# A change to a kernel

A Trainium2 kernel in raw Bass. Each change is traced through the code before it is run; then its result is given, and at the end why.

## The inputs

From the reference program:

~~~python
D_MODEL = 1024
BATCH = 1
SEQ = 256
DEPTH = 1
CHUNK = 64
Q_BLOCK = 128
EPS = 1e-6
SB_HEADS = 8
SB_HEAD_DIM = 64
SB_WIDTH = SB_HEADS * SB_HEAD_DIM
MLA_HEADS = 8
MLA_NOPE_DIM = 64
MLA_ROPE_DIM = 32
MLA_QK_DIM = MLA_NOPE_DIM + MLA_ROPE_DIM
MLA_V_DIM = 64
MLA_Q_LORA = 384
MLA_KV_LORA = 256
MLA_WIDTH = MLA_HEADS * MLA_V_DIM
ROPE_THETA = 10000.0
IN_COLS = (SB_WIDTH, SB_WIDTH, SB_WIDTH,
           MLA_Q_LORA, MLA_KV_LORA, MLA_ROPE_DIM,
           D_MODEL, D_MODEL)
IN_WIDTH = sum(IN_COLS)
IN_SPLITS = tuple(int(c) for c in np.cumsum(IN_COLS)[:-1])
N_EXPERTS = 32
TOP_K = 4
D_FF = 1024
SWIGLU_LIMIT = 7.0
SWIGLU_ALPHA = 1.702
EXPERT_BLOCK = 256
kernel_name = "hybrid_stickbreak_mla_moe_block"
_drawn_inputs = setup_inputs
def setup_inputs(seed: int = 0) -> dict:
    key = jax.random.key(seed)
    ks = jax.random.split(key, 22)
    def dense(k, shape, fan_in):
        return jax.random.normal(k, shape, jnp.float32) * (fan_in ** -0.5)
    def gain(k, shape):
        return 1.0 + 0.05 * jax.random.normal(k, shape, jnp.float32)
    def small(k, shape):
        return 0.01 * jax.random.normal(k, shape, jnp.float32)
    offsets = jax.random.randint(ks[1], (BATCH, 1), 0, 1024, dtype=jnp.int32)
    positions = jnp.arange(SEQ, dtype=jnp.int32)[None, :] + offsets
    return {
        "x": jax.random.normal(ks[0], (BATCH, SEQ, D_MODEL), jnp.float32),
        "positions": positions,
        "g_mix": gain(ks[2], (DEPTH, D_MODEL)),
        "w_in": dense(ks[3], (DEPTH, D_MODEL, IN_WIDTH), D_MODEL),
        "g_cq": gain(ks[4], (DEPTH, MLA_Q_LORA)),
        "w_uq": dense(ks[5], (DEPTH, MLA_Q_LORA, MLA_HEADS * MLA_QK_DIM), MLA_Q_LORA),
        "g_ckv": gain(ks[6], (DEPTH, MLA_KV_LORA)),
        "w_ukv": dense(ks[7], (DEPTH, MLA_KV_LORA, MLA_HEADS * (MLA_NOPE_DIM + MLA_V_DIM)), MLA_KV_LORA),
        "g_qnorm": gain(ks[8], (DEPTH, MLA_QK_DIM)),
        "g_knorm": gain(ks[9], (DEPTH, MLA_QK_DIM)),
        "w_o_sb": dense(ks[10], (DEPTH, SB_WIDTH, D_MODEL), SB_WIDTH),
        "w_o_mla": dense(ks[11], (DEPTH, MLA_WIDTH, D_MODEL), MLA_WIDTH),
        "w_out": dense(ks[12], (DEPTH, D_MODEL, D_MODEL), D_MODEL),
        "g_ffn": gain(ks[13], (DEPTH, D_MODEL)),
        "w_router": dense(ks[14], (DEPTH, D_MODEL, N_EXPERTS), D_MODEL),
        "b_router": small(ks[15], (DEPTH, N_EXPERTS)),
        "w_up": dense(ks[16], (DEPTH, N_EXPERTS, D_MODEL, 2 * D_FF), D_MODEL),
        "b_up": small(ks[17], (DEPTH, N_EXPERTS, 2 * D_FF)),
        "w_down": dense(ks[18], (DEPTH, N_EXPERTS, D_FF, D_MODEL), D_FF),
        "b_down": small(ks[19], (DEPTH, N_EXPERTS, D_MODEL)),
    }
def setup_inputs(seed=0):
    import zlib
    import numpy as np
    out = dict(_drawn_inputs(seed))
    spreads = {}
    factors = {'g_qnorm': 3.212, 'g_knorm': 3.319, 'b_up': 8.0, 'b_down': 8.0}
    for name, (base, spread) in spreads.items():
        noise = np.random.default_rng([zlib.crc32(name.encode()), seed]).standard_normal(out[name].shape)
        drawn = base * np.exp(spread * noise) if base else spread * noise
        out[name] = __import__('jax').numpy.asarray(drawn.astype(out[name].dtype))
    for name, factor in factors.items():
        out[name] = (out[name] * factor).astype(out[name].dtype)
    return out
~~~

## The kernel

This version passes the check below. Parts that the changes do not touch are left out, as marked.

~~~python
from contextlib import ExitStack
import math
import numpy as np
from concourse import mybir
from concourse.bass import ds
ALU = mybir.AluOpType
ACT = mybir.ActivationFunctionType
AX = mybir.AxisListType
F32 = mybir.dt.float32
F32R = mybir.dt.float32r
I32 = mybir.dt.int32
P = 128
D = 1024
KD = D // P
SEQ = 256
NT = SEQ // P
EPS = 1e-6
HEADS = 8
DH = 64
# ... lines 20 to 22 left out
DQK = DH + ROPE
CQ, CKV = 384, 256
QT, KVT = CQ // P, CKV // P
# ... lines 26 to 28 left out
NE = 32
# ... lines 30 to 42 left out
CAP = 64
COLS = 64
ROUNDS = SEQ // CAP
MAX_EXTRA = SEQ * TOPK // CAP
RING = 6
# ... lines 48 to 58 left out
def encoder_block(nc, x, positions, g_mix, w_in, g_cq, w_uq, g_ckv, w_ukv, g_qnorm, g_knorm, w_o_sb,
                  w_o_mla, w_out, g_ffn, w_router, b_router, w_up, b_up, w_down, b_down, out):
    chunks = plan_chunks()
    NCH = len(chunks)
# ... lines 63 to 65 left out
    def sb(name, shape, dt=F32, stack=ctx):
        return stack.enter_context(nc.sbuf_tensor(name, shape, dt))
    def sem(name):
        return ctx.enter_context(nc.semaphore(name))
# ... lines 70 to 74 left out
        q.hi, q.lo = sem(tag + "_w_hi"), sem(tag + "_w_lo")
        q.w_used = sem(tag + "_w_used")
# ... lines 77 to 83 left out
        q.act_hi, q.act_lo = sem(tag + "_act_hi"), sem(tag + "_act_lo")
        q.summed = sem(tag + "_summed")
        return q
    with ctx:
        ps = ctx.enter_context(nc.psum_tensor("ps", [P, 8, 512], F32))
# ... lines 89 to 92 left out
        ident = sb("ident", [P, P])
        ones = sb("ones", [P, P])
        before = sb("before", [P, P])
        xin = sb("xin", [P, NT, D])
        hn = sb("hn", [P, NT, D])
# ... lines 98 to 100 left out
        rank_in = sb("rank_in", [P, NT, ROUNDS, NE])
        gate_w = sb("gate_w", [P, NT, NE])
# ... lines 103 to 105 left out
        var, inv, half_vy = sb("var", [P, 40]), sb("inv", [P, 40]), sb("half_vy", [P, 40])
        br_bc = sb("br_bc", [P, NE])
        def sa(name, shape, dt=F32):
            return sb(name, shape, dt, att)
        hT = sa("hT", [P, KD, SEQ])
# ... lines 111 to 127 left out
        gT = sa("gT", [P, KD + QT + KVT])
        gq_bc = sa("gq_bc", [P, DQK])
        gk_bc = sa("gk_bc", [P, DQK])
        inv_freq = sa("inv_freq", [P, HALF])
        pos_i = sa("pos_i", [P, NT], I32)
# ... lines 133 to 140 left out
        lg = sa("lg", [P, NT, NE + 4])
        marked = sa("marked", [P, NT, NE + 4])
        top = sa("top", [P, NT, 8])
        key = sa("key", [P, NT, 8])
        chosen = sa("chosen", [P, NT, NE])
        expl = sa("expl", [P, NT, NE])
        o_sb = q_mla[:, :, :, :].rearrange("p t h d -> p (t h d)")[:, 0:4 * SEQ].rearrange("p (j s) -> p j s", j=4)
        o_mla_sb = hn[:, 0, :].rearrange("p (j s) -> p j s", j=4)
        k_mla = hn[:, :, 0:HEADS * DQK].rearrange("p t (h d) -> p t h d", h=HEADS)
        gates_flat = gates[:, :, :, :].rearrange("p k a s -> p (k a) s")
# ... lines 151 to 157 stand in the diff
        actT = sb("actT", [P, 8, 2, COLS], F32R)
        gu_sb = sb("gu_sb", [P, 2, 1024])
        y_sb = sb("y_sb", [P, D])
# ... lines 161 to 167 left out
        gate_wT = sb("gate_wT", [NE, SEQ])
# ... lines 169 to 171 left out
        loaded = [sem(f"slot{s}_loaded") for s in range(SLOTS)]
        x_in = [sem(f"x_in{t}") for t in range(NT)]
        gains_in, small_in, gffn_in, out_done = sem("gains_in"), sem("small_in"), sem("gffn_in"), sem("out_done")
        consts = sem("consts")
        filled = sem("filled")
        emptied = [sem(f"bank{b}_emptied") for b in range(2)]
        dve_s, act_s = sem("dve_steps"), sem("act_steps")
        ssq_s, xhat_s, gt_ps, gt_s = sem("sumsq"), sem("xhat"), sem("gains_turned"), sem("gains_ready")
        lat_ss, lat_rs = sem("latent_sumsq"), sem("latent_rstd")
        red_s, cs_s = sem("angles_reduced"), sem("sincos")
        mla_q_s, mla_k_s = sem("mla_q_ready"), sem("mla_k_ready")
        turn_s = sem("qk_turned")
        turn_e = [sem(f"qk_bank{b}_emptied") for b in range(4)]
        z_s, bound_s, ln_s, sp_s, r_s, cap_s, a_s, av_s = (sem(n) for n in (
            "sb_scores", "sb_bounded", "sb_log", "sb_softplus", "sb_logweights", "sb_capped", "sb_weights", "sb_pv"))
        s_s, max_s, p_s, pn_s, pt_s, pte_s, mv_s = (sem(n) for n in (
            "mla_scores", "mla_max", "mla_exp", "mla_probs", "mla_probs_turned", "mla_probsT", "mla_pv"))
# ... lines 189 to 197 stand in the diff
        again = [sem(f"chunk{c}_again") for c in range(PER_EXPERT)]
        w_upv = w_up.rearrange("l e (k p) n -> (l e) p k n", p=P)
        w_downv = w_down.rearrange("l e (k p) n -> (l e) p k n", p=P)
        xv = x.rearrange("b (t p) d -> p (b t) d", p=P)
        ov = out.rearrange("b (t p) d -> p (b t) d", p=P)
        posv = positions.rearrange("b (t p) -> p (b t)", p=P)
# ... lines 204 to 238 left out
        FILL_X = 0
# ... lines 240 to 243 left out
        FILL_BUP = 29
        FILL_MIX = 30
        FILL_OUT = 38
# ... lines 247 to 253 stand in the diff
                    "gate": FILL_GATE + i, "bup": FILL_BUP, "osb": FILL_MIX + 4 * i + 3,
                    "omla": FILL_MIX + 4 * i + 3, "wout": FILL_OUT + i, "router": FILL_LOGIT,
                    }[name]
        def bank(n):
            return ps[:, n % 2, :]
# ... lines 259 to 266 left out
        PASSES = ("a", "b", "d")
        def expert_slot(kind, k, last=False):
            return (NCH + 4 * PASSES.index("a" if last else kind) + k) % SLOTS
        def load_chunk(sp, kind, k, e, s, signal):
            dst = slot[s][:, :].rearrange("p (k n) -> p k n", k=2)
            if kind == "d":
                src = w_downv[e, :, 2 * k:2 * k + 2, :]
            else:
                c0 = 1024 * (kind == "b")
                src = w_upv[e, :, 2 * k:2 * k + 2, c0:c0 + 1024]
            sp.dma_start(dst, src).then_inc(signal, 16)
        def split_hi(act, q, s, n, at, arrived, times):
            act.wait_ge(arrived, 16 * times)
            free(act, q.w_used, n - RING + 1, q.spare * RING)
            act.activation(w_hi[:, at, :], slot[s][:, :], ACT.Copy).then_inc(q.hi, 1)
        def split_lo(dve, q, s, n, at, arrived, times):
            dve.wait_ge(arrived, 16 * times)
            dve.wait_ge(q.hi, n + 1)
            dve.tensor_tensor(slot_lo[s][:, :], slot[s][:, :], w_hi[:, at, :].bitcast(F32),
                              ALU.subtract).then_inc(q.lo, 1)
# ... lines 287 to 290 left out
        def gather(pe, q, v, puts):
            pe.wait_ge(q.pick, v + 1)
            free(pe, q.ht_hi, v, q.spare)
            free(pe, q.ht_lo, v, q.spare)
            free(pe, q.putT, puts, q.spare)
            for k in range(KD):
                for t in range(NT):
                    mm = pe.matmul(ps[:, 2, COLS * k:COLS * k + COLS], hn[:, t, P * k:P * k + P], pick[:, t, :],
                                   start=t == 0, stop=t == NT - 1)
            mm.then_inc(q.gathered, 1)
        def product(pe, q, kind, v, first, at, pn, last=False):
# ... lines 302 to 308 left out
            for k in range(4):
# ... lines 310 to 322 left out
                mm.then_inc(q.w_used, 1)
        def turn_up(pe, q, half, v, pn):
            pe.wait_ge(q.p_read, pn + 1 + q.spare)
            free(pe, q.u, 2 * v + half, q.spare)
            for g in range(2):
                for j in range(4):
                    c0 = 2 * P * j + g
                    o = COLS * (4 * g + j)
                    mm = pe.matmul(ps[:, 3, o:o + COLS], gu_sb[:, half, c0:c0 + 2 * P - 1:2], fold[:, :],
                                   start=True, stop=True)
            mm.then_inc(q.gu_turned, 1)
        def turn_put(pe, q, v, gathers):
            pe.wait_ge(q.put, v + 1)
            pe.wait_ge(q.ht_hi, gathers + q.spare)
            pe.wait_ge(q.ht_lo, gathers + q.spare)
            free(pe, q.putT, v, q.spare)
# ... lines 339 to 352 stand in the diff
            act.activation(gu_sb[:, half, :], ps[:, 0:2, :].rearrange("p b n -> p (b n)"), ACT.Copy).then_inc(q.p_read, 1)
        def copy_down(act, q, v, last):
            act.wait_ge(q.w_used, last + q.spare * RING)
            free(act, q.summed, v, q.spare)
            act.activation(y_sb[:, :], ps[:, 0:2, :].rearrange("p b n -> p (b n)"), ACT.Copy).then_inc(q.p_read, 1)
        def copy_put(act, q, v):
            act.wait_ge(q.put_turned, v + 1 + q.spare)
            free(act, q.summed, v, q.spare)
            act.activation(putT[:, :], ps[:, 2, 0:SEQ], ACT.Copy).then_inc(q.putT, 1)
        def tokens_hi(act, q, v):
            act.wait_ge(q.gathered, v + 1 + q.spare)
            act.activation(hTs[:, :, 0, :], ps[:, 2, :].rearrange("p (k c) -> p k c", k=KD), ACT.Copy
                           ).then_inc(q.ht_hi, 1)
        def sigmoid(act, q, m):
            act.wait_ge(q.glu, m + 1)
            act.activation(sig[:, :, :], u[:, 0, :, :], ACT.Sigmoid, scale=ALPHA).then_inc(q.sig, 1)
        def act_hi(act, q, half, m):
            act.wait_ge(q.act, m + 1)
            act.activation(actT[:, 4 * half:4 * half + 4, 0, :], act32[:, :, :], ACT.Copy).then_inc(q.act_hi, 1)
        def build_pick(dve, q, v, column):
            free(dve, q.gathered, v, q.spare)
            for t in range(NT):
                ins = dve.tensor_scalar(pick[:, t, :], slot_no[:, 0, :], rank_v[:, t, ds(column, 1)], None, ALU.is_equal)
            ins.then_inc(q.pick, 1)
        def build_put(dve, q, v, column, e):
            free(dve, q.put_turned, v, q.spare)
            for t in range(NT):
                ins = dve.tensor_scalar(put[:, t, :, :], slot_no[:, :, :], rank_v[:, t, ds(column, 1)],
                                        gate_w[:, t, ds(e, 1)], ALU.is_equal, ALU.mult)
            ins.then_inc(q.put, 1)
        def tokens_lo(dve, q, v):
            dve.wait_ge(q.ht_hi, v + 1 + q.spare)
            dve.tensor_tensor(hTs[:, :, 1, :], ps[:, 2, :].rearrange("p (k c) -> p k c", k=KD),
                              hTs[:, :, 0, :].bitcast(F32), ALU.subtract).then_inc(q.ht_lo, 1)
        def gate_up(dve, q, half, m, e):
# ... lines 388 to 398 left out
        def times_sigmoid(dve, q, m):
            dve.wait_ge(q.sig, m + 1)
            dve.wait_ge(q.gated, m + 1)
            dve.tensor_tensor(act32[:, :, :], gated[:, :, :], sig[:, :, :], ALU.mult).then_inc(q.act, 1)
        def act_lo(dve, q, half, m):
            dve.wait_ge(q.act_hi, m + 1)
            dve.tensor_tensor(actT[:, 4 * half:4 * half + 4, 1, :], act32[:, :, :],
                              actT[:, 4 * half:4 * half + 4, 0, :].bitcast(F32), ALU.subtract).then_inc(q.act_lo, 1)
        rank_v = rank_in[:, :, :, :].rearrange("p t r e -> p t (r e)")
        PASS_AT = {"a": 0, "b": 4, "d": 8}
        def first_chunk(i, kind):
            if isinstance(i, int) and i == 0:
                return PASS_AT[kind]
            if isinstance(i, int) and i == NE:
                return 12 * NE - 4
            return 12 * i - 4 + PASS_AT[kind]
        def place(i, kind):
            return (PASS_AT[kind] - 4 * (not (isinstance(i, int) and i == 0))
                    - 8 * (isinstance(i, int) and i == NE)) % RING
        def pass_number(i, kind):
            if isinstance(i, int) and i == 0:
                return PASS_AT[kind] // 4
            if isinstance(i, int) and i == NE:
                return 3 * NE - 1
            return 3 * i - 1 + PASS_AT[kind] // 4
        def arrival(i, kind, k):
            last = isinstance(i, int) and i == NE
# ... lines 426 to 534 stand in the diff
            with eng.If(n > 0):
                start()
                with eng.Fori(0, n) as j:
                    column = eng.value_load(visit_i[0:1, 0, ds(j, 1)], min_val=0, max_val=ROUNDS * NE - 1)
                    e = eng.value_load(visit_i[0:1, 1, ds(j, 1)], min_val=0, max_val=NE - 1)
# ... lines 540 to 543 left out
        def _(sp):
            def leave(sp, n):
                if n - SLOTS >= NCH - 1:
                    sp.wait_ge(acc_s, 1)
                elif n >= SLOTS:
                    sp.wait_ge(filled, last_fill(chunks[n - SLOTS]) + 1)
            for t in range(NT):
# ... lines 551 to 556 stand in the diff
                for k in range(4):
# ... lines 558 to 579 stand in the diff
                    for k in range(4):
                        load_chunk(sp, kind, k, e, expert_slot(kind, k), again[4 * PASSES.index(kind) + k])
            further(sp, start, load_again)
            for t in range(NT):
                sp.wait_ge(out_s, 2 * (t + 1))
                sp.dma_start(ov[:, t, :], xin[:, t, :]).then_inc(out_done, 16)
            sp.wait_ge(out_done, 16 * NT)
        @block.gpsimd
        def _(pool):
# ... lines 589 to 633 left out
            for r in range(1, ROUNDS):
                c = NE * (r - 1)
                last = pool.tensor_scalar(more[:, 0, c:c + NE], count[0:1, :], float(CAP * r), None, ALU.is_gt)
# ... lines 637 to 645 left out
            for v in range(MAX_EXTRA):
                for i in range(2):
                    link(pool.tensor_scalar(found[:, :], more[:, a, :], float(v + 1), None, ALU.is_equal))
                    link(pool.tensor_tensor(found[:, :], found[:, :], codes[:, i, :], ALU.mult))
                    link(pool.tensor_reduce(visit_f[:, i, v:v + 1], found[:, :], AX.XYZWC, ALU.add))
# ... lines 651 to 663 stand in the diff
                ins.then_inc(act_s, 1)
                act.wait_ge(act_s, steps[0])
            def root(i):
# ... lines 667 to 673 stand in the diff
            root(0)
            act.wait_ge(gt_ps, 1)
            act.activation(gT[:, :], ps[:, 7, 0:KD + QT + KVT], ACT.Copy).then_inc(gt_s, 1)
            act.wait_ge(gt_s, 1)
            for n in (0, 2):
                act.wait_ge(filled, FILL_X + n + 1)
                for i in range(2):
                    k = 2 * n + i
                    last = act.activation(hT[:, k, :], bank(n)[:, SEQ * i:SEQ * i + SEQ], ACT.Copy,
                                          scale=gT[:, k:k + 1])
                last.then_inc(emptied[n % 2], 1)
            for n in range(3):
                b = bank(FILL_LAT + n)
                act.wait_ge(filled, FILL_LAT + n + 1)
# ... lines 688 to 693 left out
                for i in range(w):
                    j = 2 * n + i
                    last = act.activation(cT[:, j, :], b[:, SEQ * i:SEQ * i + SEQ], ACT.Copy,
# ... lines 697 to 755 left out
            act.wait_ge(emptied[1], FILL_BUP // 2)
            act.activation(gates[:, :, :, :], gates[:, :, :, :], ACT.Sigmoid).then_inc(mix_s, 1)
            n = FILL_BUP
            act.wait_ge(filled, n + 1)
            act.activation(b_upT[:, :, :, :, :], bank(n).rearrange("p (a b j e) -> p a b j e", a=2, b=2, j=4),
                           ACT.Copy).then_inc(emptied[n % 2], 1)
            act.dma_start(g_ffn_bc, g_ffn[0, :].partition_broadcast(P)).then_inc(gffn_in, 16)
            act.preload_act_table(ACT.Sqrt)
            for i in range(4):
                act.wait_ge(x1_s, i + 1)
                for t in range(NT):
                    c = 120 + 4 * t + i
                    last = act.activation(hn[:, t, 256 * i:256 * i + 256], xin[:, t, 256 * i:256 * i + 256],
                                          ACT.Square, accum_out=st[:, c:c + 1])
                last.then_inc(sum_in, 1)
            root(4)
            for n in (FILL_H2, FILL_H2 + 2):
                act.wait_ge(filled, n + 1)
# ... lines 774 to 787 stand in the diff
                act.sem_inc(extra.putT, 1)
            def visit(j, column, e):
                def hi(kind):
                    for k in range(4):
                        c = 4 * PASSES.index(kind) + k
                        split_hi(act, extra, expert_slot(kind, k), 12 * j + c, c % RING, again[c], j + 1)
# ... lines 794 to 807 left out
        def _(dve):
# ... lines 809 to 813 left out
            def rstd(i, parts, ready=None):
                a, b = RMS[i]
                v, y, t = var[:, a:b], inv[:, a:b], half_vy[:, a:b]
                for src, width, c0, c1 in parts:
                    last = dve.tensor_scalar(var[:, c0:c1], src, 1.0 / width, EPS, ALU.mult, ALU.add)
# ... lines 819 to 829 left out
            for t in range(NT):
                dve.wait_ge(x_in[t], 16)
# ... lines 832 to 837 stand in the diff
            for t in range(NT):
                last = dve.tensor_scalar(ang[:, t, :], inv_freq[:, :], pos_f[:, t:t + 1], None, ALU.mult)
            link(last)
            dve.tensor_scalar(turns[:, 0, :, :], ang[:, :, :], 1.0 / (2 * math.pi), None, ALU.mult)
            link(dve.tensor_scalar(turns[:, 1, :, :], ang[:, :, :], 1.0 / (2 * math.pi), 0.25, ALU.mult, ALU.add))
            link(dve.tensor_scalar(turns[:, :, :, :], turns[:, :, :, :], ROUNDER, ROUNDER, ALU.add, ALU.subtract))
            for a in range(2):
                last = dve.scalar_tensor_tensor(out=red[:, a, :, :], in0=turns[:, a, :, :], scalar=-TWO_PI_1,
                                                in1=ang[:, :, :], op0=ALU.mult, op1=ALU.add)
            link(last)
            for part in (TWO_PI_2, TWO_PI_3):
                link(dve.scalar_tensor_tensor(out=red[:, :, :, :], in0=turns[:, :, :, :], scalar=-part,
                                              in1=red[:, :, :, :], op0=ALU.mult, op1=ALU.add))
# ... lines 851 to 864 stand in the diff
            for m in range(8):
                n = FILL_UP + m
                if n % 2 == 0:
                    continue
                dve.wait_ge(filled, n + 1)
                dst, src, scale = up_piece(m)
                dve.tensor_scalar(dst, src, scale, None, ALU.mult).then_inc(emptied[1], 1)
# ... lines 872 to 874 left out
            dve.wait_ge(emptied[0], (FILL_QKV + 1) // 2)
            dve.wait_ge(emptied[1], FILL_QKV // 2)
# ... lines 877 to 903 left out
            for t in range(NT):
                last = dve.tensor_tensor(sqk[:, t, :, :], kv[:, t, :, 0:DH], kv[:, t, :, 0:DH], ALU.mult)
# ... lines 906 to 910 left out
            for t in range(NT):
                last = dve.tensor_scalar(st[:, 80 + 8 * t:88 + 8 * t], st[:, 80 + 8 * t:88 + 8 * t],
# ... lines 913 to 960 left out
            for m in range(KD):
                n = FILL_MIX + m
                dve.wait_ge(filled, n + 1)
                dve.tensor_tensor(gates[:, m, :, :], gates[:, m, :, :], bank(n).rearrange("p (a s) -> p a s", a=2),
                                  ALU.mult).then_inc(emptied[n % 2], 1)
                dve.wait_ge(emptied[n % 2], n // 2 + 1)
                dve.tensor_tensor(gates[:, m, 0, :], gates[:, m, 0, :], gates[:, m, 1, :], ALU.add).then_inc(mix_s, 1)
            for i in range(4):
                n = FILL_OUT + i
                dve.wait_ge(filled, n + 1)
                xs = xin[:, :, 256 * i:256 * i + 256]
                dve.tensor_tensor(xs, xs, bank(n).rearrange("p (t s) -> p t s", t=NT), ALU.add).then_inc(
                    emptied[n % 2], 1)
                dve.wait_ge(emptied[n % 2], n // 2 + 1)
                dve.sem_inc(x1_s, 1)
            dve.memset(lg[:, :, NE:NE + 4], -BIG_RANK)
            link(dve.memset(key[:, :, TOPK:8], -BIG_RANK))
            dve.wait_ge(sum_in, 4)
# ... lines 979 to 987 stand in the diff
                dve.tensor_copy(h2T[:, k:k + 2, :], bank(n).rearrange("p (j s) -> p j s", j=2)).then_inc(emptied[1], 1)
            n = FILL_LOGIT
            dve.wait_ge(filled, n + 1)
            dve.tensor_tensor(lg[:, :, 0:NE], bank(n)[:, 0:NT * NE].rearrange("p (t e) -> p t e", t=NT),
                              br_bc[:, :].unsqueeze(1).to_broadcast([P, NT, NE]), ALU.add).then_inc(emptied[0], 1)
            dve.wait_ge(emptied[0], n // 2 + 1)
# ... lines 994 to 1018 stand in the diff
            link(dve.reciprocal(st[:, 134:136], st[:, 132:134]))
            for t in range(NT):
# ... lines 1021 to 1028 stand in the diff
            def visit(j, column, e):
                def lo(kind):
                    for k in range(4):
                        c = 4 * PASSES.index(kind) + k
                        split_lo(dve, extra, expert_slot(kind, k), 12 * j + c, c % RING, again[c], j + 1)
# ... lines 1034 to 1037 left out
                for half in range(2):
                    m = 2 * j + half
                    gate_up(dve, extra, half, m, e)
                    times_sigmoid(dve, extra, m)
                    act_lo(dve, extra, half, m)
                build_put(dve, extra, j, column, e)
# ... lines 1044 to 1052 stand in the diff
        def _(pe):
            def fill(n):
                if n >= 2:
                    pe.wait_ge(emptied[n % 2], n // 2)
# ... lines 1057 to 1198 left out
            mm.then_inc(filled, 1)
            pe.wait_ge(oe_s, 4)
            for m in range(KD):
# ... lines 1202 to 1208 left out
                mm.then_inc(filled, 1)
            pe.wait_ge(mix_s, 1 + KD)
            for i in range(4):
                n = FILL_OUT + i
                fill(n)
                w = weights(("wout", i))
                for t in range(NT):
                    for k in range(KD):
# ... lines 1217 to 1224 stand in the diff
                    for t in range(NT):
                        k = 2 * m + i
                        mm = pe.transpose(bank(n)[:, SEQ * i + P * t:SEQ * i + P * t + P], hn[:, t, P * k:P * k + P],
                                          ident[:, :])
                mm.then_inc(filled, 1)
            n = FILL_LOGIT
            fill(n)
            pe.wait_ge(emptied[1], n // 2)
# ... lines 1233 to 1237 left out
            mm.then_inc(filled, 1)
            n = FILL_RANK
            fill(n)
            pe.wait_ge(chosen_s, 1)
            for c, terms in enumerate((((before, 0),), ((ones, 0), (before, 1)), ((ones, 0), (ones, 1)))):
                for i, (mat, t) in enumerate(terms):
                    mm = pe.matmul(bank(n)[:, NE * c:NE * c + NE], mat[:, :], chosen[:, t, :], start=i == 0,
# ... lines 1245 to 1266 stand in the diff
                pe.sem_inc(extra.gu_turned, 2)
                pe.sem_inc(extra.put_turned, 1)
                pe.sem_inc(extra.summed, 1)
# ... lines 1270 to 1299 left out
~~~

## The check

Each version is built for the chip and then run in the instruction-level simulator with its race detector on. The run must end, and the outputs must be finite and agree with the reference within bounds. A version can fail by a data race, a semaphore race, a deadlock, NaN or inf, wrong values, a read of memory that it has not written, or a refusal by the build. The simulator fills memory that was never written with NaN and refuses most reads of bytes that still belong to an earlier tile.

## Change 1, to the kernel above

~~~diff
--- before.py
+++ after.py
@@ -151,7 +151,6 @@
         cT, sqT = gates_flat[:, 0:5, :], gates_flat[:, 5:10, :]
         g_ffn_bc = kv[:, 0, :, :].rearrange("p h d -> p (h d)")
         h2T = hT
-        att_bytes = nc.sbuf_bytes_remaining
         att.close()
         w_hi = sb("w_hi", [P, RING, SLOT], F32R)
         hTs = sb("hTs", [P, KD, 2, COLS], F32R)
@@ -189,9 +188,10 @@
         oe_s = sem("heads_out")
         recip_s, root_s = sem("rms_recip"), sem("rms_root")
         mix_s, x1_s, h2_s = sem("mixed"), sem("x1_ready"), sem("h2_ready")
-        top_s, expl_s, chosen_s, rank_s, count_s, wt_s = (sem(n) for n in (
-            "logits_shifted", "logits_exp", "chosen_ready", "ranks_ready", "counts_ready", "gate_w_turned"))
+        top_s, expl_s, chosen_s, count_s, wt_s = (sem(n) for n in (
+            "logits_shifted", "logits_exp", "chosen_ready", "counts_ready", "gate_w_turned"))
         acc_s, pool_s, visits_s, out_s = sem("bias_summed"), sem("pool_steps"), sem("visits_ready"), sem("out_ready")
+        gwt_ps, last_s = sem("gate_w_in_psum"), sem("last_expert_summed")
         gw_s, sum_in = sem("gate_w_ready"), sem("x1_squares")
         main = visit_semaphores("v", 0)
         extra = visit_semaphores("x", 1)
@@ -247,7 +247,6 @@
         FILL_H2 = 42
         FILL_LOGIT = 46
         FILL_RANK = 47
-        FILL_WT = 48
         def last_fill(c):
             name, i = c
             return {"lat": FILL_LAT + i, "uq": FILL_UP + 2 * i + 1, "ukv": FILL_UP + 7, "qkv": FILL_QKV + i,
@@ -339,14 +338,17 @@
             for t in range(NT):
                 mm = pe.transpose(ps[:, 2, P * t:P * t + P], put[:, t, :, :].rearrange("p a c -> p (a c)"), ident[:, :])
             mm.then_inc(q.put_turned, 1)
-        def add_visit(pe, q, v, pn):
+        def add_visit(pe, q, v, pn, each=None):
             pe.wait_ge(q.p_read, pn + 1 + q.spare)
             pe.wait_ge(q.putT, v + 1 + q.spare)
             for t in range(NT):
                 for b in range(2):
                     mm = pe.matmul(ps[:, 4 + 2 * t + b, :], putT[:, P * t:P * t + P], y_sb[:, 512 * b:512 * b + 512],
                                    start=False, stop=False, skip_group_check=True)
-            mm.then_inc(q.summed, 1)
+                    if each is not None:
+                        mm.then_inc(each, 1)
+            if each is None:
+                mm.then_inc(q.summed, 1)
         def copy_up(act, q, half, v, last):
             act.wait_ge(q.w_used, last + q.spare * RING)
             free(act, q.gu_turned, 2 * v + half - 1, 2 * q.spare)
@@ -426,109 +428,74 @@
             s = expert_slot(kind, k, last)
             before_experts = len(range(s, NCH, SLOTS))
             return s, loaded[s], before_experts + (NE + 1 if last else i if kind == "d" else i + 1)
-        def pe_body(pe, q, i, cur, prev, prev2, nxt):
-            if cur:
-                product(pe, q, "a", i, first_chunk(i, "a"), place(i, "a"), pass_number(i, "a"))
-            if prev:
-                turn_up(pe, q, 1, i - 1, pass_number(i - 1, "b"))
-            if prev2:
-                add_visit(pe, q, i - 2, pass_number(i - 1, "d"))
-            if cur:
-                product(pe, q, "b", i, first_chunk(i, "b"), place(i, "b"), pass_number(i, "b"))
-            if nxt:
-                gather(pe, q, i + 1, i - 1)
-            if prev:
-                product(pe, q, "d", i - 1, first_chunk(i, "d"), place(i, "d"), pass_number(i, "d"),
-                        last=isinstance(i, int) and i == NE)
-            if cur:
-                turn_up(pe, q, 0, i, pass_number(i, "a"))
-            if prev:
-                turn_put(pe, q, i - 1, i + 2 if nxt else NE)
-        def act_body(act, q, i, cur, prev, prev2, nxt):
-            def hi(kind, k):
-                s, arrived, times = arrival(i, kind, k)
-                split_hi(act, q, s, first_chunk(i, kind) + k, (place(i, kind) + k) % RING, arrived, times)
-            if cur:
-                hi("a", 0)
-                hi("a", 1)
-            if prev2:
-                copy_down(act, q, i - 2, first_chunk(i - 1, "d") + 4)
-                copy_put(act, q, i - 2)
-            if cur:
-                hi("a", 2)
-            if prev:
-                sigmoid(act, q, 2 * (i - 1))
-            if cur:
-                hi("a", 3)
-            if prev:
-                act_hi(act, q, 0, 2 * (i - 1))
-            if cur:
-                hi("b", 0)
-                hi("b", 1)
-                copy_up(act, q, 0, i, first_chunk(i, "a") + 4)
-                hi("b", 2)
-            if prev:
-                sigmoid(act, q, 2 * (i - 1) + 1)
-            if cur:
-                hi("b", 3)
-            if prev:
-                act_hi(act, q, 1, 2 * (i - 1) + 1)
-                hi("d", 0)
-                hi("d", 1)
-                hi("d", 2)
-            if cur:
-                copy_up(act, q, 1, i, first_chunk(i, "b") + 4)
-            if nxt:
-                tokens_hi(act, q, i + 1)
-            if prev:
-                hi("d", 3)
-        def dve_body(dve, q, i, cur, prev, prev2, nxt):
-            def lo(kind, k):
-                s, arrived, times = arrival(i, kind, k)
-                split_lo(dve, q, s, first_chunk(i, kind) + k, (place(i, kind) + k) % RING, arrived, times)
-            if cur:
-                lo("a", 0)
-                lo("a", 1)
-            if prev:
-                gate_up(dve, q, 0, 2 * (i - 1), i - 1)
-            if cur:
-                lo("a", 2)
-            if prev:
-                times_sigmoid(dve, q, 2 * (i - 1))
-            if cur:
-                lo("a", 3)
-            if prev:
-                act_lo(dve, q, 0, 2 * (i - 1))
-            if cur:
-                lo("b", 0)
-                lo("b", 1)
-            if prev:
-                gate_up(dve, q, 1, 2 * (i - 1) + 1, i - 1)
-            if cur:
-                lo("b", 2)
-            if prev:
-                times_sigmoid(dve, q, 2 * (i - 1) + 1)
-            if nxt:
-                build_pick(dve, q, i + 1, i + 1)
-            if cur:
-                lo("b", 3)
-            if prev:
-                act_lo(dve, q, 1, 2 * (i - 1) + 1)
-                lo("d", 0)
-                build_put(dve, q, i - 1, i - 1, i - 1)
-                lo("d", 1)
-                lo("d", 2)
-            if nxt:
-                tokens_lo(dve, q, i + 1)
-            if prev:
-                lo("d", 3)
-        def bodies(eng, body):
-            body(eng, main, 0, True, False, False, True)
-            body(eng, main, 1, True, True, False, True)
-            with eng.Fori(2, NE - 1) as i:
-                body(eng, main, i, True, True, True, True)
-            body(eng, main, NE - 1, True, True, True, False)
-            body(eng, main, NE, False, True, True, False)
+        def hi(act, i, kind, k):
+            s, arrived, times = arrival(i, kind, k)
+            split_hi(act, main, s, first_chunk(i, kind) + k, (place(i, kind) + k) % RING, arrived, times)
+        def lo(dve, i, kind, k):
+            s, arrived, times = arrival(i, kind, k)
+            split_lo(dve, main, s, first_chunk(i, kind) + k, (place(i, kind) + k) % RING, arrived, times)
+        def main_product(pe, i, kind):
+            product(pe, main, kind, i - (kind == "d"), first_chunk(i, kind), place(i, kind), pass_number(i, kind),
+                    last=isinstance(i, int) and i == NE)
+        def pe_body(pe, i, before2=True):
+            main_product(pe, i, "a")
+            turn_up(pe, main, 1, i - 1, pass_number(i - 1, "b"))
+            if before2:
+                add_visit(pe, main, i - 2, pass_number(i - 1, "d"))
+            main_product(pe, i, "b")
+            gather(pe, main, i + 1, i - 1)
+            main_product(pe, i, "d")
+            turn_up(pe, main, 0, i, pass_number(i, "a"))
+            turn_put(pe, main, i - 1, i + 2)
+        def act_up_passes(act, i, before2=True):
+            hi(act, i, "a", 0)
+            hi(act, i, "a", 1)
+            if before2:
+                copy_down(act, main, i - 2, first_chunk(i - 1, "d") + 4)
+                copy_put(act, main, i - 2)
+            hi(act, i, "a", 2)
+            sigmoid(act, main, 2 * (i - 1))
+            hi(act, i, "a", 3)
+            act_hi(act, main, 0, 2 * (i - 1))
+            hi(act, i, "b", 0)
+            hi(act, i, "b", 1)
+            copy_up(act, main, 0, i, first_chunk(i, "a") + 4)
+            hi(act, i, "b", 2)
+            sigmoid(act, main, 2 * (i - 1) + 1)
+            hi(act, i, "b", 3)
+            act_hi(act, main, 1, 2 * (i - 1) + 1)
+            for k in range(3):
+                hi(act, i, "d", k)
+            copy_up(act, main, 1, i, first_chunk(i, "b") + 4)
+        def act_body(act, i, before2=True):
+            act_up_passes(act, i, before2)
+            tokens_hi(act, main, i + 1)
+            hi(act, i, "d", 3)
+        def dve_up_passes(dve, i, picks):
+            lo(dve, i, "a", 0)
+            lo(dve, i, "a", 1)
+            gate_up(dve, main, 0, 2 * (i - 1), i - 1)
+            lo(dve, i, "a", 2)
+            times_sigmoid(dve, main, 2 * (i - 1))
+            lo(dve, i, "a", 3)
+            act_lo(dve, main, 0, 2 * (i - 1))
+            lo(dve, i, "b", 0)
+            lo(dve, i, "b", 1)
+            gate_up(dve, main, 1, 2 * (i - 1) + 1, i - 1)
+            lo(dve, i, "b", 2)
+            times_sigmoid(dve, main, 2 * (i - 1) + 1)
+            if picks:
+                build_pick(dve, main, i + 1, i + 1)
+            lo(dve, i, "b", 3)
+            act_lo(dve, main, 1, 2 * (i - 1) + 1)
+            lo(dve, i, "d", 0)
+            build_put(dve, main, i - 1, i - 1, i - 1)
+            lo(dve, i, "d", 1)
+        def dve_body(dve, i):
+            dve_up_passes(dve, i, True)
+            lo(dve, i, "d", 2)
+            tokens_lo(dve, main, i + 1)
+            lo(dve, i, "d", 3)
         def further(eng, start, body):
             eng.wait_ge(visits_s, 1)
             n = eng.value_load(visit_i[0:1, 2, 0:1], min_val=0, max_val=MAX_EXTRA)
@@ -551,6 +518,11 @@
                 sp.dma_start(xin[:, t, :], xv[:, t, :]).then_inc(x_in[t], 16)
             for n, c in enumerate(chunks):
                 leave(sp, n)
+                if n == 3:
+                    sp.dma_start(pos_i[:, :], posv, allow_slow_non_contiguous=True).then_inc(small_in, 16)
+                    sp.dma_start(gq_bc[:, :], g_qnorm[0, :].partition_broadcast(P)).then_inc(small_in, 16)
+                    sp.dma_start(gk_bc[:, :], g_knorm[0, :].partition_broadcast(P)).then_inc(small_in, 16)
+                    sp.dma_start(br_bc[:, :], b_router[0, :].partition_broadcast(P)).then_inc(small_in, 16)
                 dst, src = chunk(c)
                 sp.dma_start(dst, src).then_inc(loaded[n % SLOTS], 16)
             for kind in ("a", "b"):
@@ -558,22 +530,28 @@
                     leave(sp, NCH + 4 * PASSES.index(kind) + k)
                     s, arrived, _ = arrival(0, kind, k)
                     load_chunk(sp, kind, k, 0, s, arrived)
-            def body(i, kinds, before_kind=None):
-                for kind in kinds:
-                    e = i - 1 if kind == "d" else i
+            def again_chunk(i, kind, k, before_kind=None):
+                sp.wait_ge(main.w_used, first_chunk(i - 1, before_kind or kind) + k + 1)
+                s, arrived, _ = arrival(i, kind, k)
+                load_chunk(sp, kind, k, i - (kind == "d"), s, arrived)
+            def first_down(k):
+                leave(sp, NCH + 8 + k)
+                s, arrived, _ = arrival(1, "d", k)
+                load_chunk(sp, "d", k, 0, s, arrived)
+            for k in range(3):
+                first_down(k)
+            for kind in ("a", "b"):
+                for k in range(4):
+                    again_chunk(1, kind, k)
+            first_down(3)
+            with sp.Fori(2, NE) as i:
+                for kind in PASSES:
                     for k in range(4):
-                        if isinstance(i, int) and i == 1 and kind == "d":
-                            leave(sp, NCH + 8 + k)
-                        else:
-                            sp.wait_ge(main.w_used, first_chunk(i - 1, before_kind or kind) + k + 1)
-                        s, arrived, _ = arrival(i, kind, k)
-                        load_chunk(sp, kind, k, e, s, arrived)
-            body(1, "dab")
-            with sp.Fori(2, NE) as i:
-                body(i, PASSES)
-            body(NE, "d", "a")
+                        again_chunk(i, kind, k)
+            for k in range(4):
+                again_chunk(NE, "d", k, "a")
             def start():
-                sp.wait_ge(main.summed, NE)
+                sp.wait_ge(last_s, 2 * NT)
             def load_again(j, column, e):
                 sp.wait_ge(extra.summed, j + extra.spare)
                 for kind in PASSES:
@@ -651,13 +629,10 @@
             pool.tensor_copy(visit_i[:, :, :], visit_f[:, :, :]).then_inc(visits_s, 1)
         @block.scalar
         def _(act):
+            act.preload_act_table(ACT.Sqrt)
             act.dma_start(gains[0:KD, :], g_mix.rearrange("l (k p) -> (l k) p", p=P)).then_inc(gains_in, 16)
             act.dma_start(gains[KD:KD + QT, :], g_cq.rearrange("l (k p) -> (l k) p", p=P)).then_inc(gains_in, 16)
             act.dma_start(gains[KD + QT:, :], g_ckv.rearrange("l (k p) -> (l k) p", p=P)).then_inc(gains_in, 16)
-            act.dma_start(pos_i[:, :], posv, allow_slow_non_contiguous=True).then_inc(small_in, 16)
-            act.dma_start(gq_bc[:, :], g_qnorm[0, :].partition_broadcast(P)).then_inc(small_in, 16)
-            act.dma_start(gk_bc[:, :], g_knorm[0, :].partition_broadcast(P)).then_inc(small_in, 16)
-            act.dma_start(br_bc[:, :], b_router[0, :].partition_broadcast(P)).then_inc(small_in, 16)
             steps = [0]
             def link(ins):
                 steps[0] += 1
@@ -667,7 +642,6 @@
                 a, b = RMS[i]
                 act.wait_ge(recip_s, i + 1)
                 act.activation(inv[:, a:b], inv[:, a:b], ACT.Sqrt).then_inc(root_s, 1)
-            act.preload_act_table(ACT.Sqrt)
             for t in range(NT):
                 act.wait_ge(x_in[t], 16)
                 act.activation(hn[:, t, :], xin[:, t, :], ACT.Square, accum_out=st[:, t:t + 1]).then_inc(ssq_s, 1)
@@ -774,14 +748,38 @@
                 k = 2 * (n - FILL_H2)
                 act.activation(h2T[:, k:k + 2, :], bank(n).rearrange("p (j s) -> p j s", j=2), ACT.Copy
                                ).then_inc(emptied[0], 1)
+            act.wait_ge(filled, FILL_LOGIT + 1)
+            hi(act, 0, "a", 0)
+            hi(act, 0, "a", 1)
             act.wait_ge(top_s, 1)
             act.activation(expl[:, :, :], expl[:, :, :], ACT.Exp).then_inc(expl_s, 1)
+            for kind, k in (("a", 2), ("a", 3), ("b", 0), ("b", 1)):
+                hi(act, 0, kind, k)
             tokens_hi(act, main, 0)
-            act.wait_ge(filled, FILL_WT + 1)
-            act.activation(gate_wT[:, :], ps[0:NE, 0, 0:SEQ], ACT.Copy).then_inc(wt_s, 1)
-            bodies(act, act_body)
-            copy_down(act, main, NE - 1, first_chunk(NE, "d") + 4)
-            copy_put(act, main, NE - 1)
+            act.wait_ge(gwt_ps, 1)
+            act.activation(gate_wT[:, :], ps[0:NE, 3, 0:SEQ], ACT.Copy).then_inc(wt_s, 1)
+            hi(act, 0, "b", 2)
+            copy_up(act, main, 0, 0, first_chunk(0, "a") + 4)
+            hi(act, 0, "b", 3)
+            copy_up(act, main, 1, 0, first_chunk(0, "b") + 4)
+            tokens_hi(act, main, 1)
+            act_body(act, 1, before2=False)
+            with act.Fori(2, NE - 1) as i:
+                act_body(act, i)
+            w, v = NE - 2, NE - 1
+            act_up_passes(act, v)
+            hi(act, v, "d", 3)
+            sigmoid(act, main, 2 * v)
+            act_hi(act, main, 0, 2 * v)
+            for k in range(3):
+                hi(act, NE, "d", k)
+            copy_down(act, main, w, first_chunk(v, "d") + 4)
+            copy_put(act, main, w)
+            sigmoid(act, main, 2 * v + 1)
+            hi(act, NE, "d", 3)
+            act_hi(act, main, 1, 2 * v + 1)
+            copy_put(act, main, v)
+            copy_down(act, main, v, first_chunk(NE, "d") + 4)
             def start():
                 act.sem_inc(extra.p_read, 1)
                 act.sem_inc(extra.ht_hi, 1)
@@ -832,6 +830,14 @@
             rstd(0, ((st[:, 0:2], D, 0, 2),))
             for t in range(NT):
                 dve.tensor_scalar(hn[:, t, :], xin[:, t, :], inv[:, t:t + 1], None, ALU.mult).then_inc(xhat_s, 1)
+            dve.wait_ge(gt_s, 1)
+            for n in (1, 3):
+                dve.wait_ge(filled, FILL_X + n + 1)
+                for i in range(2):
+                    k = 2 * n + i
+                    last = dve.tensor_scalar(hT[:, k, :], bank(n)[:, SEQ * i:SEQ * i + SEQ], gT[:, k:k + 1], None,
+                                             ALU.mult)
+                last.then_inc(emptied[1], 1)
             dve.wait_ge(small_in, 16 * 4)
             dve.wait_ge(consts, CONSTS)
             link(dve.tensor_copy(pos_f[:, :], pos_i[:, :]))
@@ -851,14 +857,6 @@
             link(dve.tensor_scalar(red[:, 1, :, :], red[:, 1, :, :], math.pi / 2, None, ALU.add))
             lim = 3.1415925
             dve.tensor_scalar(red[:, :, :, :], red[:, :, :, :], lim, -lim, ALU.min, ALU.max).then_inc(red_s, 1)
-            dve.wait_ge(gt_s, 1)
-            for n in (1, 3):
-                dve.wait_ge(filled, FILL_X + n + 1)
-                for i in range(2):
-                    k = 2 * n + i
-                    last = dve.tensor_scalar(hT[:, k, :], bank(n)[:, SEQ * i:SEQ * i + SEQ], gT[:, k:k + 1], None,
-                                             ALU.mult)
-                last.then_inc(emptied[1], 1)
             dve.wait_ge(lat_ss, 1)
             rstd(1, ((ps[:, 7, 0:2], CQ, 2, 4), (ps[:, 7, 2:4], CKV, 4, 6)), lat_rs)
             dve.wait_ge(lat_rs, 1)
@@ -979,9 +977,11 @@
             link(dve.tensor_reduce(st[:, 128:130], st[:, 120:128].rearrange("p (t i) -> p t i", t=NT), AX.X, ALU.add))
             rstd(4, ((st[:, 128:130], D, 38, 40),))
             dve.wait_ge(gffn_in, 16)
-            for t in range(NT):
-                dve.scalar_tensor_tensor(out=hn[:, t, :], in0=xin[:, t, :], scalar=inv[:, 38 + t:39 + t], in1=g_ffn_bc,
-                                         op0=ALU.mult, op1=ALU.mult).then_inc(h2_s, 1)
+            for c in (0, 512):
+                for t in range(NT):
+                    dve.scalar_tensor_tensor(out=hn[:, t, c:c + 512], in0=xin[:, t, c:c + 512],
+                                             scalar=inv[:, 38 + t:39 + t], in1=g_ffn_bc[:, c:c + 512],
+                                             op0=ALU.mult, op1=ALU.mult).then_inc(h2_s, 1)
             for n in (FILL_H2 + 1, FILL_H2 + 3):
                 dve.wait_ge(filled, n + 1)
                 k = 2 * (n - FILL_H2)
@@ -994,25 +994,27 @@
             for t in range(NT):
                 last = dve.max(top[:, t, :], lg[:, t, 0:NE])
             link(last)
-            for t in range(NT):
-                last = dve.tensor_scalar(expl[:, t, :], lg[:, t, 0:NE], top[:, t, 0:1], None, ALU.subtract)
-            last.then_inc(top_s, 1)
             link(dve.tensor_copy(key[:, :, 0:TOPK], top[:, :, 0:TOPK]))
             for t in range(NT):
                 last = dve.match_replace(marked[:, t, :], key[:, t, :], lg[:, t, :], BIG_RANK)
             link(last)
             dve.tensor_scalar(chosen[:, :, :], marked[:, :, 0:NE], BIG_RANK, None, ALU.is_ge).then_inc(chosen_s, 1)
+            for t in range(NT):
+                last = dve.tensor_scalar(expl[:, t, :], lg[:, t, 0:NE], top[:, t, 0:1], None, ALU.subtract)
+            last.then_inc(top_s, 1)
             dve.wait_ge(chosen_s, 1)
+            lo(dve, 0, "a", 0)
             n = FILL_RANK
             dve.wait_ge(filled, n + 1)
             pos = bank(n)[:, 0:NT * NE].rearrange("p (t e) -> p t e", t=NT)
             link(dve.scalar_tensor_tensor(out=rank_in[:, :, 0, :], in0=pos, scalar=1.0, in1=chosen[:, :, :],
                                           op0=ALU.add, op1=ALU.mult))
-            for r in range(1, ROUNDS):
-                dve.tensor_scalar(rank_in[:, :, r, :], rank_in[:, :, 0, :], -1.0 - CAP * r, None, ALU.add)
             link(dve.tensor_scalar(rank_in[:, :, 0, :], rank_in[:, :, 0, :], -1.0, None, ALU.add))
             build_pick(dve, main, 0, 0)
+            for r in range(1, ROUNDS):
+                dve.tensor_scalar(rank_in[:, :, r, :], rank_in[:, :, 0, :], -CAP * r, None, ALU.add)
             dve.tensor_copy(count[:, :], bank(n)[:, NT * NE:NT * NE + NE]).then_inc(count_s, 1)
+            lo(dve, 0, "a", 1)
             dve.wait_ge(expl_s, 1)
             link(dve.tensor_tensor(expl[:, :, :], expl[:, :, :], chosen[:, :, :], ALU.mult))
             link(dve.tensor_reduce(st[:, 132:134], expl[:, :, :], AX.X, ALU.add))
@@ -1021,8 +1023,31 @@
                 last = dve.tensor_scalar(gate_w[:, t, :], expl[:, t, :], st[:, 134 + t:135 + t], None, ALU.mult)
             last.then_inc(gw_s, 1)
             dve.wait_ge(gw_s, 1)
+            lo(dve, 0, "a", 2)
+            lo(dve, 0, "a", 3)
             tokens_lo(dve, main, 0)
-            bodies(dve, dve_body)
+            lo(dve, 0, "b", 0)
+            build_pick(dve, main, 1, 1)
+            for k in range(1, 4):
+                lo(dve, 0, "b", k)
+            tokens_lo(dve, main, 1)
+            dve_body(dve, 1)
+            with dve.Fori(2, NE - 1) as i:
+                dve_body(dve, i)
+            v = NE - 1
+            dve_up_passes(dve, v, False)
+            gate_up(dve, main, 0, 2 * v, v)
+            lo(dve, v, "d", 2)
+            times_sigmoid(dve, main, 2 * v)
+            lo(dve, v, "d", 3)
+            act_lo(dve, main, 0, 2 * v)
+            for k in range(3):
+                lo(dve, NE, "d", k)
+            build_put(dve, main, v, v, v)
+            gate_up(dve, main, 1, 2 * v + 1, v)
+            times_sigmoid(dve, main, 2 * v + 1)
+            lo(dve, NE, "d", 3)
+            act_lo(dve, main, 1, 2 * v + 1)
             def start():
                 dve.sem_inc(extra.ht_lo, 1)
                 dve.sem_inc(extra.u, 1)
@@ -1044,9 +1069,9 @@
                 lo("d")
                 dve.wait_ge(extra.summed, j + 1 + extra.spare)
             further(dve, start, visit)
-            dve.wait_ge(main.summed, NE)
             for t in range(NT):
                 for b in range(2):
+                    dve.wait_ge(last_s, 2 * t + b + 1)
                     xs = xin[:, t, 512 * b:512 * b + 512]
                     dve.tensor_tensor(xs, xs, ps[:, 4 + 2 * t + b, :], ALU.add).then_inc(out_s, 1)
         @block.tensor
@@ -1217,8 +1242,9 @@
                         mm = pe.matmul(bank(n)[:, 256 * t:256 * t + 256], gates[:, k, 0, P * t:P * t + P], w[:, k, :],
                                        start=k == 0, stop=k == KD - 1)
                 mm.then_inc(filled, 1)
-            pe.wait_ge(h2_s, NT)
             for m in range(4):
+                if m % 2 == 0:
+                    pe.wait_ge(h2_s, NT * (m // 2 + 1))
                 n = FILL_H2 + m
                 fill(n)
                 for i in range(2):
@@ -1245,22 +1271,38 @@
                                    stop=i == len(terms) - 1)
             mm.then_inc(filled, 1)
             gather(pe, main, 0, 0)
-            n = FILL_WT
-            fill(n)
             pe.wait_ge(gw_s, 1)
             for t in range(NT):
-                mm = pe.transpose(ps[0:NE, 0, P * t:P * t + P], gate_w[:, t, :], ident[:, :])
-            mm.then_inc(filled, 1)
+                mm = pe.transpose(ps[0:NE, 3, P * t:P * t + P], gate_w[:, t, :], ident[:, :])
+            mm.then_inc(gwt_ps, 1)
+            pe.wait_ge(count_s, 1)
+            main_product(pe, 0, "a")
+            main_product(pe, 0, "b")
+            gather(pe, main, 1, 0)
             pe.wait_ge(wt_s, 1)
-            pe.wait_ge(count_s, 1)
+            turn_up(pe, main, 0, 0, pass_number(0, "a"))
             w = weights(("bdown", 0))
             for t in range(NT):
                 for b in range(2):
                     mm = pe.matmul(ps[:, 4 + 2 * t + b, :], gate_wT[:, P * t:P * t + P], w[:, 512 * b:512 * b + 512],
                                    start=True, stop=False, skip_group_check=True)
             mm.then_inc(acc_s, 1)
-            bodies(pe, pe_body)
-            add_visit(pe, main, NE - 1, pass_number(NE, "d"))
+            pe_body(pe, 1, before2=False)
+            with pe.Fori(2, NE - 1) as i:
+                pe_body(pe, i)
+            w, v = NE - 2, NE - 1
+            main_product(pe, v, "a")
+            turn_up(pe, main, 1, w, pass_number(w, "b"))
+            add_visit(pe, main, NE - 3, pass_number(w, "d"))
+            main_product(pe, v, "b")
+            turn_up(pe, main, 0, v, pass_number(v, "a"))
+            main_product(pe, v, "d")
+            turn_put(pe, main, w, NE)
+            turn_up(pe, main, 1, v, pass_number(v, "b"))
+            add_visit(pe, main, w, pass_number(v, "d"))
+            turn_put(pe, main, v, NE)
+            main_product(pe, NE, "d")
+            add_visit(pe, main, v, pass_number(NE, "d"), last_s)
             def start():
                 pe.sem_inc(extra.w_used, RING)
                 pe.sem_inc(extra.gathered, 1)
~~~

### Trace

1. The diff in order:
 - `att_bytes` goes.
 - `rank_s` goes; `gwt_ps` and `last_s` come in.
 - `FILL_WT` goes.
 - `add_visit` gains `each`.
 - `bodies` and its per-engine bodies are split. `hi`, `lo` and `main_product` stand alone, and expert 0 and the tail (`v = NE - 1`) are written out by hand.
 - SP takes the four `small_in` DMAs at chunk 3. The `d` loads of expert 0 move ahead of expert 1's `a`/`b`, except k=3.
 - SP's `start` and DVE's final add wait on `last_s`.
 - ACT preloads Sqrt earlier and splits weights of expert 0 before the softmax.
 - DVE moves `hT` earlier, halves the `hn` writes, reorders the router and writes out its tail.
 - PE waits `h2_s` in two halves, turns `gate_w` into bank 3 instead of bank 0, runs expert 0 before the bias matmuls, and has a new tail.

2. `small_in`: there are still four DMAs of 16, and DVE waits for `16 * 4`. SP issues them before chunk 3 with no new wait that depends on DVE. This closes.

3. `h2_s`: there are four increments in order t0c0, t1c0, t0c512, t1c512. PE waits 2 at m=0 and 4 at m=2. m=0,1 read k=0..3, which is columns 0..511, and m=2,3 read columns 512..1023. The values match.

4. Ranks: the new order first makes row 0 equal rank-1 with -1.0, linked, and then row r is row 0 minus 64r. The old form was row 0 before the subtraction, minus 1 and 64r. The values are equal. `build_pick(…, 0, 0)` reads column 0 only, and it comes after the link.

5. Bank 0 and 1 reuse without `fill(FILL_WT)`. Could product a of expert 0 overwrite the rank bank? PE waits `count_s`, which DVE raises on the last read of bank 1, after the linked read of `pos`. Bank 0's logits were read before `chosen_s`, which PE waited for before ranking. Closed by `pe.wait_ge(count_s, 1)`.

6. Bank 3 holds the turned `gate_w`. ACT waits `gwt_ps` and signals `wt_s`; PE waits `wt_s` before `turn_up(pe, main, 0, 0, …)` writes bank 3. This closes.

7. `w_hi` is allocated after `att.close()`, so it lies over attention storage. ACT now writes places 0 and 1 after `filled >= FILL_LOGIT + 1`. `h2T` (that is `hT`) was last read by the logit matmuls, so that wait covers it. `lg`, `expl` and their neighbours are declared last in that stack, after `hT` and the large buffers; several sizes are left out, so the exact offset cannot be formed. `hTs` sits just above `w_hi`, and the earlier order already wrote it with only `expl_s`-type ordering. No printed line shows an overlap.

8. Expert 0 start-up, hunting a cycle. ACT's hi a0 and a1 need only loads. DVE's lo a0 needs hi 1. `top_s` precedes that. Then `expl_s`, `gw_s`, `gwt_ps` follow. hi b2 has n=6 and needs `w_used >= 1`. That is product a's first chunk, whose inputs DVE supplies with lo a0 and `tokens_lo` 0. hi b3 needs 2. `gather` 1 needs `pick >= 2`, built after lo b0, whose hi n=4 needs no use count. No cycle appears.

9. SP start-up. Is `acc_s` demanded too early? It is raised now after both products of expert 0. `expert_slot` spans 12 chunks; with 12 slots, only n=NCH+11 meets `n - SLOTS >= NCH - 1`, and that is `first_down(3)`, issued after expert 1's `a` and `b`. Those wait `w_used` 1..4 and 5..8. Consistent; `SLOTS` itself is left out.

10. A middle trip, i=5. First chunks are a=56, b=60, d=64, and PE runs a, b, d. ACT order: a0, a1, then `copy_down(act, main, 3, first_chunk(4, "d") + 4)`, which waits `w_used >= 56`. Only later does it run `act_hi(act, main, 0, 8)`. So before `actT` is rewritten for expert 4, ACT has seen the whole down product of expert 3 finish. `act_hi` itself waits only `q.act`, so that `copy_down` is what guards `actT` in the loop. `act_lo` waits `act_hi` and inherits it.

11. The tail, v=31, w=30. PE: a (368..371), `turn_up(1,30)`, `add_visit` 29, b (372..375), `turn_up(0,31)`, then `main_product(pe, v, "d")`. The last is expert 30's down product, chunks 376..379. It is the reader of expert 30's `actT`. ACT: `act_up_passes(act, v)` ends with `copy_up(…, 1, 31, 376)`. Then come `hi(act, v, "d", 3)`, `sigmoid(act, main, 62)`, `act_hi(act, main, 0, 62)`, and only after those `copy_down(act, main, w, first_chunk(v, "d") + 4)`, which waits 380.

12. Question: is something else holding `act_hi(…, 0, 62)` behind the reads of expert 30? Known to ACT:
 - `copy_up` gives `w_used >= 376`.
 - hi d3 has n=379 and waits 379-5=374.
 - `sigmoid` waits `glu >= 63`.
 - `act_hi` waits `act >= 63`.

 The last two come from DVE: `gate_up(dve, main, 0, 62, 31)`, lo d2, `times_sigmoid` 62. `gate_up` consumes the bank 3 result of `turn_up(0,31)`, which PE issues before product d. lo d2 waits hi 379. None says that chunks 376 or 377 were consumed.
 Lines 388 to 398 of `gate_up` are left out, but it receives no chunk number to wait `w_used` with.

13. Do the bytes coincide? `actT` is `[P, 8, 2, COLS]`, one copy. `act_hi` half 0 writes `actT[:, 0:4, 0, :]`. Down chunk k holds rows of blocks 2k and 2k+1, so chunks 0 and 1 (376, 377) contract with blocks 0..3. The body of `product` is partly left out, yet the down product has no other activation source. ACT's write and PE's reads are therefore unordered. The Trainium skill says the engines run in parallel and synchronise only through semaphores. `act_lo(dve, main, 0, 62)` follows `act_hi` and lo d3, the latter waiting only for its load and `hi >= 380`, so it is equally unordered. Half 1 is safe: it follows `copy_down` of w.

14. Other tail counts. `p_read` copies go 91, 92, 93, 94, 95, in the products' order. Final place is (8-4-8)%6=2, equal to 380%6. `copy_down(31)` needs `summed` 31, which `add_visit` 30 raises before the last product. `turn_put` 31 needs `putT` 31, from `copy_put` 30. No deadlock. `last_s` reaches 4, and the readers wait 1..4.

15. Forecast: start-up, bank reuse and counts hold. The tail lets ACT overwrite half 0 of `actT` for expert 31 while expert 30's down product may still read it, with no semaphore between. A data race on SBUF is expected on every schedule the detector examines. The left-out interiors of `gate_up` and `product` are the remaining doubt.

Verdict before the run: it fails with a data race (chance of passing: 17 in 100).

### Result

The version failed with a data race.

~~~text
RaceCondition: Single-core race (core 0)
WRITE(actT) without proper synchronization with prior op READ(actT) which is PE instruction #4882, but this WRITE is only synchronized with PE instructions through #4878.
Prior Instruction I-3853 :  PE Matmult out=[dt.float32@ps_set+512:[[4096, 128], [1, 512]]] in=[dt.float32r@slot3_lo_set+512:[[2048, 128], [1, 512]], dt.float32r@actT_set:[[1024, 128], [1, 128]]] start_tensor_calc=False stop_tensor_calc=False tile_size=(128, 128) tile_position=(0, 0) 
Current Instruction I-1171 : ACT Activation wait:S[v_act]>=63 out=[dt.float32r@actT_set:[[1024, 128], [128, 4], [1, 64]]] in=[dt.float32@act32_set:[[256, 128], [1, 256]], 0, 1, 0] func=ActivationFunctionType.Copy  update:S[v_act_hi]++1
~~~

## Trying a fix

Steps 11 to 13 found this. The WRITE is `act_hi(act, main, 0, 2 * v)` with `v_act` at 63. The READ, PE #4882, takes block 0 of `actT` in expert 30's down product, while ACT is synchronised only through #4878. ACT needs a `w_used` wait before that write.

~~~diff
--- before.py
+++ after.py
@@ -771,4 +771,5 @@
             hi(act, v, "d", 3)
             sigmoid(act, main, 2 * v)
+            act.wait_ge(main.w_used, first_chunk(v, "d") + 4)
             act_hi(act, main, 0, 2 * v)
             for k in range(3):
~~~

The wait for 380 puts ACT's write behind chunks 376 to 379, and `act_lo` inherits that through `act_hi`. PE can reach 380 without it: ACT has already issued `copy_up` and hi 379, and DVE's lo d3 comes before its `act_lo`. No count changes and no cycle appears. The remaining risk is a second fault in the final visit or the extra visits, which the stopped run had not reached. Chance of passing: 88 in 100.

The patched version passed the check.

The run confirms that the ordered write to `actT` passes, in the simulator only; the patched version was not run on a chip. The patch cures the race, but 380 is likely more order than needed: by step 13, 378 covers the readers of half 0. The 378 rests on the partly left-out body of `product`. The wait for 380 gives up the overlap of that `act_hi`, and of the `hi(act, NE, "d", k)` calls behind it, with chunks 378 and 379. The printed code shows no second place to mend.

## Why change 1 failed

Before the change, the `i = NE` body ran `copy_down(act, q, i - 2, first_chunk(i - 1, "d") + 4)` ahead of `act_hi(act, q, 0, 2 * (i - 1))`, so the wait for the down product came before the rewrite of half 0. The hand-written tail swapped the two, and PE's new tail also issues `turn_up(0,31)` before expert 30's down product, so that the wait on `v_act` no longer covers its reads.

The deciding rule, from the Trainium skill's architecture page, is that engines synchronise only through semaphores. A chip could therefore feed expert 31's activations into expert 30's sum.

The trace in hindsight. Steps 11 to 13 decided it, and their values 376, 374, 63 and 380 recount correctly. The run confirms the ACT write against the PE read; the `act_lo` conflict of step 13 was not reported.

Step 1 is false in "`d` loads of expert 0 move ahead of expert 1's `a`/`b`, except k=3". `body(1, "dab")` already put all four ahead; only k=3 moves, to behind them.

Step 10 overstates when it calls `copy_down` what guards `actT` in the loop. At i=5, `hi(act, i, "a", 3)` also comes before `act_hi(act, main, 0, 8)`. With n=59 it asks for `w_used` 54 by the count that step 12 uses, which already covers chunks 52 and 53, the likely readers of half 0. The `i = NE` body had no `a` splits; there `copy_down` was one guard. Step 7's remark on `hTs` omits that `tokens_hi` also waits for `gathered`. Step 8 is false in saying that hi a0 and a1 need only loads: `act.wait_ge(filled, FILL_LOGIT + 1)` stands before them, as step 7 says. That wait needs only PE's logit matmuls, so it closes no cycle.

Step 9 rested on an unprinted `SLOTS` of 12, and step 7 on left-out sizes. Step 12 left `gate_up`'s interior open; the message shows that nothing there supplied the order. The patched version's pass settles the other start-up and tail doubts for the simulator.

To carry over. When a pipelined loop's last trips are unrolled and reordered by hand, list for each single-copy buffer which earlier wait protected its rewrite. Check that this wait, or another that gives the needed order, still comes before the write, with a count that covers the last reader of the bytes written.
